# A change to a kernel

A Trainium2 kernel in raw Bass. Each change is traced through the code before it is run; then its result is given, and at the end why.

## The inputs

From the reference program:

~~~python
D_MODEL = 1024
BATCH = 1
SEQ = 512
DEPTH = 2
GRID_W = 64
CTX_LEN = 256
N_EVEN = (DEPTH + 1) // 2
N_ODD = DEPTH // 2
MIX_WIDTH = D_MODEL
HGRN_WIDTH = MIX_WIDTH // 2
HGRN_HEAD_DIM = 128
HGRN_HEADS = HGRN_WIDTH // HGRN_HEAD_DIM
CHUNK = 64
DIFF_WIDTH = MIX_WIDTH - HGRN_WIDTH
DIFF_HEAD_DIM = 64
DIFF_HEADS = DIFF_WIDTH // (2 * DIFF_HEAD_DIM)
Q_BLOCK = 128
ROPE_THETA = 10000.0
EVEN_IN = 5 * HGRN_WIDTH + 3 * DIFF_WIDTH
CONV_WIDTH = 3
N_EXPERTS = 16
EXPERT_FF = 1024
EC_CAPACITY = 2
MOD_CHUNKS = 6
EPS = 1e-6
kernel_name = "hybrid_hgrn2_diffattn_shortconv_ecmoe_dit"
_drawn_inputs = setup_inputs
def setup_inputs(seed: int = 0) -> dict:
    key = jax.random.key(seed)
    ks = jax.random.split(key, 24)
    D = D_MODEL
    def nrm(k, shape, scale):
        return jax.random.normal(k, shape, jnp.float32) * scale
    return {
        "x": nrm(ks[0], (BATCH, SEQ, D), 1.0),
        "c": nrm(ks[1], (BATCH, D), 1.0),
        "ctx": nrm(ks[2], (BATCH, CTX_LEN, D), 1.0),
        "c_ctx": nrm(ks[3], (D,), 1.0),
        "mod_w": nrm(ks[4], (DEPTH, D, MOD_CHUNKS * D), 0.3 * D ** -0.5),
        "mod_b": nrm(ks[5], (DEPTH, MOD_CHUNKS * D), 0.02),
        "norm1_g": 1.0 + nrm(ks[6], (DEPTH, D), 0.02),
        "norm2_g": 1.0 + nrm(ks[7], (DEPTH, D), 0.02),
        "even_w_in": nrm(ks[8], (N_EVEN, D, EVEN_IN), D ** -0.5),
        "even_w_out": nrm(ks[9], (N_EVEN, MIX_WIDTH, D), MIX_WIDTH ** -0.5),
        "hgrn_lb_logits": nrm(ks[10], (N_EVEN, 2, HGRN_WIDTH), 1.0),
        "hgrn_norm_g": 1.0 + nrm(ks[11], (N_EVEN, HGRN_HEADS, HGRN_HEAD_DIM), 0.02),
        "diff_qnorm_g": 1.0 + nrm(ks[12], (N_EVEN, DIFF_HEAD_DIM), 0.02),
        "diff_knorm_g": 1.0 + nrm(ks[13], (N_EVEN, DIFF_HEAD_DIM), 0.02),
        "diff_lambda": nrm(ks[14], (N_EVEN, 4, DIFF_HEAD_DIM), 0.1),
        "diff_subln_g": 1.0 + nrm(ks[15], (N_EVEN, 2 * DIFF_HEAD_DIM), 0.02),
        "conv_w_in": nrm(ks[16], (N_ODD, D, 3 * D), D ** -0.5),
        "conv_w": nrm(ks[17], (N_ODD, CONV_WIDTH, D), CONV_WIDTH ** -0.5),
        "conv_w_out": nrm(ks[18], (N_ODD, D, D), D ** -0.5),
        "router_w": nrm(ks[19], (DEPTH, D, N_EXPERTS), D ** -0.5),
        "exp_w_gate": nrm(ks[20], (DEPTH, N_EXPERTS, D, EXPERT_FF), D ** -0.5),
        "exp_w_up": nrm(ks[21], (DEPTH, N_EXPERTS, D, EXPERT_FF), D ** -0.5),
        "exp_w_down": nrm(ks[22], (DEPTH, N_EXPERTS, EXPERT_FF, D), EXPERT_FF ** -0.5),
    }
def setup_inputs(seed=0):
    import zlib
    import numpy as np
    out = dict(_drawn_inputs(seed))
    spreads = {}
    factors = {'norm1_g': 6.795,
     'norm2_g': 8.0,
     'hgrn_norm_g': 8.0,
     'diff_qnorm_g': 8.0,
     'diff_knorm_g': 8.0,
     'diff_lambda': 6.274,
     'diff_subln_g': 31.417}
    for name, (base, spread) in spreads.items():
        noise = np.random.default_rng([zlib.crc32(name.encode()), seed]).standard_normal(out[name].shape)
        drawn = base * np.exp(spread * noise) if base else spread * noise
        out[name] = jnp.asarray(drawn.astype(out[name].dtype))
    for name, factor in factors.items():
        out[name] = (out[name] * factor).astype(out[name].dtype)
    return out
~~~

## The kernel

This version passes the check below. Parts that the changes do not touch are left out, as marked.

~~~python
from contextlib import ExitStack
import math
import numpy as np
import concourse.bass as bass
from concourse import mybir
P = 128
D = 1024
T = 512
TC = 256
KT = D // P
TT = T // P
CT = TC // P
GRID_W = 64
HH = 4
HD = 128
AH = 4
AD = 64
CH = 128
NC = T // CH
LEVELS = 7
E = 16
CAP = 2 * T // E
EPS = 1e-6
LAM_INIT = 0.8 - 0.6 * math.exp(0.0)
ROPE_THETA = 10000.0
SLOTS = 3
F32 = mybir.dt.float32
U8 = mybir.dt.uint8
ALU = mybir.AluOpType
ACT = mybir.ActivationFunctionType
AX = mybir.AxisListType.X
KB = 256
class Job:
    def __init__(self, lead, banks, count, owners):
        self.lead, self.banks, self.count, self.owners = lead, banks, count, owners
class BankPlan:
    def __init__(self):
        self.used = [0] * 8
        self.owner = [None] * 8
    def job(self, *banks):
        lead = banks[0]
        self.used[lead] += 1
        owners = []
        for b in banks:
            if self.owner[b] is not None and self.owner[b] not in owners:
                owners.append(self.owner[b])
        j = Job(lead, banks, self.used[lead], owners)
        for b in banks:
            self.owner[b] = j
        return j
    def loop(self, per, leads, times):
        base = list(self.used)
        for b in range(8):
            self.used[b] += per[b] * times
        for b in range(8):
            self.owner[b] = Job(leads[b], (b,), self.used[leads[b]], [])
        return base
class Chain:
    def __init__(self, eng, sem):
        self.eng, self.sem, self.n, self.base, self.turn, self.per = eng, sem, 0, 0, None, 0
    def __call__(self, ins):
        self.n += 1
        ins.then_inc(self.sem, 1)
        if self.turn is None:
            self.eng.wait_ge(self.sem, self.n)
        else:
            self.eng.wait_ge(self.sem, self.turn * self.per + self.n)
    def enter(self, turn, per):
        self.base, self.turn, self.per = self.n, turn, per
    def leave(self, times):
        assert self.n - self.base == self.per, (self.n - self.base, self.per)
        self.n = self.base + self.per * times
        self.turn = None
def build(nc, a, out, stop=None, tap=None):
    bp = BankPlan()
    J = {}
# ... lines 77 to 81 left out
        for half in range(2):
# ... lines 83 to 105 left out
    def score_jobs(h, t):
        J["s0", h, t] = bp.job(0, 1)
        J["s1", h, t] = bp.job(2, 3)
# ... lines 109 to 130 left out
    SLOT = LEVELS + 1
    assert 3 * (len(halves) - 1) + 5 < SLOT * len(heads)
    def tail_jobs(d, h):
        J["ho", d, h] = bp.job(6)
        for c in range(NC - 1):
            J["kv", d, h, c] = bp.job(5)
# ... lines 137 to 155 left out
    def out_jobs(l):
        J["grow", l] = bp.job(4, 5)
        for t in range(TT):
            for half in range(2):
                J["y", l, t, half] = bp.job((2 * t + half) % 4)
    LOOP_PER = [2, 0, 1, 0, 2, 2, 5, 4]
    LOOP_LEAD = [0, 0, 2, 2, 4, 5, 6, 7]
    loop_base = {}
    def moe_jobs(l):
        for kt in range(KT):
            J["h2T", l, kt] = bp.job(kt)
        J["router", l] = bp.job(1)
        J["logit", l] = bp.job(0)
        J["affT", l] = bp.job(1)
        J["slotT", l] = bp.job(2)
        J["grow2", l] = bp.job(6, 7)
        loop_base[l] = bp.loop(LOOP_PER, LOOP_LEAD, E // 2)
# ... lines 173 to 177 left out
    for part in "bcv":
# ... lines 179 to 182 left out
    def w_in(j):
        return a["even_w_in"][0][:, j * D:(j + 1) * D]
    chunks = {}
    stream = []
    slot_last = {}
    slot_used = [0] * SLOTS
    def chunk(name, slot, src, last_job):
        slot_used[slot] += 1
        chunks[name] = (slot, slot_used[slot])
        stream.append((slot, src, slot_last.get(slot), name))
        slot_last[slot] = last_job
# ... lines 194 to 200 left out
    for m in mods1:
        chunk(("mod", m), (n + 1) % 2, a["mod_w"][m[0]][:, m[1] * D:(m[1] + 1) * D], J["modr", m, 1]); n += 1
    chunk("wo", (n + 1) % 2, a["even_w_out"][0], J["y", 0, TT - 1, 1]); n += 1
    assert chunks["wo"][0] == 1
    head0 = list(stream)
    stream.clear()
    def experts(l):
        first = [slot_last.get(s) for s in range(3)]
        b = loop_base[l]
        slot_last[0] = slot_last[1] = slot_last[2] = Job(0, (0,), b[0] + LOOP_PER[0] * E // 2, [])
        return first
    first0 = experts(0)
    chunk("cb", 1, a["conv_w_in"][0][:, 0:D], J["conv", "b", KT - 1])
    chunk("cc", 2, a["conv_w_in"][0][:, D:2 * D], J["conv", "c", KT - 1])
    chunk("cv", 0, a["conv_w_in"][0][:, 2 * D:3 * D], J["conv", "v", KT - 1])
    chunk("co", 1, a["conv_w_out"][0], J["y", 1, TT - 1, 1])
    head1 = list(stream)
    first1 = experts(1)
    with ExitStack() as ctx:
        def sb(name, shape, dt=F32):
            return ctx.enter_context(nc.sbuf_tensor(name, shape, dt))
        def sem(name):
            return ctx.enter_context(nc.semaphore(name))
        ring = sb("ring", [P, SLOTS, KT, D])
        annex = ring[:, 2, :, :].rearrange("p k n -> p (k n)")
        room = sb("room", [P, 92 * KB])
        ident = sb("ident", [P, P])
        rope_sin = sb("rope_sin", [P, TT, AD])
        iota = sb("iota", [P, CAP])
        masks = sb("masks", [P, 2, LEVELS + 1, CH], U8)
        ones = sb("ones", [P, TC])
        reset = sb("reset", [P, 2, T])
        rowsA = room[:, 60 * KB:60 * KB + P]
        rowsB = room[:, 61 * KB:61 * KB + P]
        colsA = sb("colsA", [P, P])
        colsB = sb("colsB", [P, 96])
        silc = sb("silc", [P, KT, 32])
        fold = sb("fold", [P, E])
        astat = sb("astat", [P, 16, 8])
        modc = sb("modc", [P, 2, 6, KT])
        modx = sb("modx", [P, 2, KT])
        scaleA = sb("scaleA", [P, 5, KT])
        grow = sb("grow", [P, D])
        small = sb("small", [P, 256])
        gains = sb("gains", [P, AD + AD + 2 * AD])
        slotc = sb("slotc", [P, TT, E])
        aff = sb("aff", [P, TT, E])
        router = sb("router", [P, KT, 32])
        def view(at_kb, *shape, base=None):
            base = room if base is None else base
            size = 1
            for s in shape:
                size *= s
            v = base[:, int(at_kb * KB):int(at_kb * KB) + size]
            if len(shape) == 1:
                return v
            names = "abcd"[:len(shape)]
            spec = "p (" + " ".join(names) + ") -> p " + " ".join(names)
            return v.rearrange(spec, **{k: s for k, s in zip(names[:-1], shape[:-1])})
        xs = view(0, TT, D)
        xn = view(16, TT, D)
        x6 = view(16, TT + CT, D)
        hT = view(76, KT, T)
        hcT = view(68, KT, TC)
        yT = view(52, KT, T)
# ... lines 266 to 283 left out
        cb = [view(12, HH, TC, base=annex), view(8, HH, TC)]
# ... lines 285 to 302 left out
        root_h = view(44, HH, T)
        h2T = view(76, KT, T)
        sel = view(41, 4, T)
        onehot = view(49, TT, 2, CAP)
        gated = view(51, TT, 2, CAP)
        spread = view(53, T)
        xe = view(55, KT, P)
        sil = view(59, D)
        parts = view(59, T)
        actb = view(32, D)
        actT = view(63, KT, P)
        ye = view(67, D)
        junk_moe = view(36, D)
        xtmp = view(70, 2, T)
        bT = view(16, KT, T)
        cT = view(32, KT, T)
        uT = view(48, T + 2)
        vT = view(51, T)
        ycT = view(54, KT, T)
        ps = ctx.enter_context(nc.psum_tensor("ps", [P, 8, 512], F32))
        psf = ps[:, :, :].rearrange("p b n -> p (b n)")
        def bank(b, n=512):
            return ps[:, b, 0:n]
        def half_slot(q):
            return ring[:, q // 2, 4 * (q % 2):4 * (q % 2) + 4, :]
        full = [sem(f"bank_full{b}") for b in range(8)]
        free = [sem(f"bank_free{b}") for b in range(8)]
        ring_full = [sem(f"ring_full{s}") for s in range(SLOTS)]
        consts_in = sem("consts_in")
        rows_in = sem("rows_in")
        x_in = sem("x_in")
# ... lines 334 to 337 left out
        squares_ready = sem("squares_ready")
# ... lines 339 to 368 left out
        hroot_out = sem("hroot_out")
        x_ready = sem("x_ready")
        logit_exp = sem("logit_exp")
        aff_ready = sem("aff_ready")
        slot_ready = sem("slot_ready")
        onehot_ready = sem("onehot_ready")
        gated_ready = sem("gated_ready")
        gates_half = sem("gates_half")
        ups_half = sem("ups_half")
        downs_half = sem("downs_half")
        exp_full = [sem(f"exp_full{q}") for q in range(6)]
        ycT_ready = sem("ycT_ready")
        out_done = sem("out_done")
        stops = ["A", "B", "C", "D", "M0", "X"]
        upto = stops.index(stop) if stop else 99
        locals_of_build = locals()
        block = ctx.enter_context(nc.Block())
        @block.sync
        def _(sp):
            def load_chunk(slot, src, owner):
                if owner is not None:
                    sp.wait_ge(full[owner.lead], owner.count)
                sp.dma_start(ring[:, slot], src.rearrange("(k p) n -> p k n", p=P)).then_inc(ring_full[slot], 16)
            for dst, src in ((ident, "c_ident"), (rope_cos, "c_cos"), (rope_sin, "c_sin"),
                             (iota, "c_iota"), (masks_in, "c_masks")):
# ... lines 394 to 400 left out
            for at, src in rows:
                sp.dma_start(rowsA[at:at + src.shape[0], :], src).then_inc(rows_in, 16)
            sp.dma_start(rowsB[0:96, :], a["mod_b"].rearrange("l (k p) -> (l k) p", p=P)).then_inc(rows_in, 16)
            for t in range(CT):
# ... lines 405 to 418 left out
            if upto >= 4:
                sp.wait_ge(y_hgrn, HH)
                sp.dma_start(xs, a["x"][0].rearrange("(t p) d -> p t d", p=P)).then_inc(x_again, 16)
            def load_experts(l, first):
                tables = (a["exp_w_gate"][l], a["exp_w_up"][l], a["exp_w_down"][l])
                sp.dma_start(router[:, :, 0:E], a["router_w"][l].rearrange("(k p) e -> p k e", p=P)).then_inc(router_in[l], 16)
                base = loop_base[l]
                def load(j, i, turn=0):
                    halves = tables[j // 4].rearrange("e (h r) n -> (e h) r n", h=2)
                    at = i * 4 + (4 * turn + 2 * (j % 2) + (j // 2) % 2)
                    src = halves[bass.ds(at, 1)].rearrange("o (k p) n -> p (o k) n", p=P)
                    sp.dma_start(half_slot(j % 6), src).then_inc(exp_full[j % 6], 16)
                def second_half(i):
                    sp.wait_ge(gates_half, i + (l * 8 + 1))
                    load(6, i)
                    load(7, i)
                    sp.wait_ge(full[0], i * 2 + (base[0] + 1))
                    load(8, i)
                    load(9, i)
                    sp.wait_ge(ups_half, i + (l * 8 + 1))
                    load(10, i)
                    load(11, i)
                for j in range(2 * (1 - l), 6):
                    if first[j // 2] is not None:
                        sp.wait_ge(full[first[j // 2].lead], first[j // 2].count)
                    load(j, 0)
                with sp.Fori(0, E // 2 - 1) as i:
# ... lines 446 to 469 left out
        def _(pe):
            def open_(j):
                for o in j.owners:
                    pe.wait_ge(free[o.lead], o.count)
                return j
            def taken(j):
                pe.wait_ge(free[j.lead], j.count)
            def arrived(name):
                slot, n = chunks[name]
                pe.wait_ge(ring_full[slot], 16 * n)
                return ring[:, slot]
            def mod(m, half):
                j = open_(J["modr", m, half])
                w = arrived(("mod", m))
                for k in range(KT):
                    q = k % 4
                    mm = nc.tensor.matmul(ps[32 * q:32 * q + 32, j.lead, :], silc[:, k, :],
                                          w[:, k, half * 512:(half + 1) * 512], start=(k < 4), stop=(k >= 4))
                mm.then_inc(full[j.lead], 1)
            def mod_turn(m, half):
                taken(J["modr", m, half])
                j = open_(J["modc", m, half])
                for q in range(4):
                    mm = nc.tensor.matmul(bank(j.lead)[:, 2 * q:2 * q + 2], modrow[:, (4 * half + q) * P:(4 * half + q + 1) * P],
                                          fold[:, 0:2], start=True, stop=True)
                mm.then_inc(full[j.lead], 1)
            def tok_product(j, h, tile, w, n0):
                open_(j)
                for k in range(KT):
                    mm = nc.tensor.matmul(bank(j.lead), h[:, k, tile * P:(tile + 1) * P], w[:, k, n0:n0 + 512],
                                          start=(k == 0), stop=(k == KT - 1))
                mm.then_inc(full[j.lead], 1)
            def feat_product(j, h, n, w, n0):
                open_(j)
                for k in range(KT):
                    mm = nc.tensor.matmul(bank(j.lead, n), w[:, k, n0:n0 + P], h[:, k, 0:n],
                                          start=(k == 0), stop=(k == KT - 1))
                mm.then_inc(full[j.lead], 1)
            def turn(j, pieces):
                open_(j)
                at = 512 * j.lead
                for piece in pieces:
                    rows = piece.shape[0]
                    cols = piece.shape[1]
                    mm = nc.tensor.transpose(psf[0:cols, at:at + rows], piece, ident[0:rows, 0:rows])
                    at += rows
                mm.then_inc(full[j.lead], 1)
# ... lines 517 to 557 left out
            def scores(h, t):
                for m in range(2):
                    j = open_(J[f"s{m}", h, t])
                    f = slice(m * AD, (m + 1) * AD)
                    for k0, kn in ((0, T), (T, TC)):
                        mm = nc.tensor.matmul(psf[:, 512 * j.lead + k0:512 * j.lead + k0 + kn],
                                              qT[f, h, t * P:(t + 1) * P], kT[f, h, k0:k0 + kn],
                                              start=True, stop=True)
                    mm.then_inc(full[j.lead], 1)
# ... lines 567 to 624 left out
            for n, (d, h) in enumerate(heads):
                for L in range(SLOT):
# ... lines 627 to 651 left out
                    for c in range(NC):
                        cc = slice(c * CH, (c + 1) * CH)
                        mm = nc.tensor.matmul(bank(j.lead)[:, cc], kk[:, cc], qq[:, cc], start=True, stop=True)
                    mm.then_inc(full[j.lead], 1)
                    if L == 1 and n:
                        tail(*heads[n - 1])
            tail(*heads[-1])
            for h in range(HH):
                pe.wait_ge(sq_ready, h + 1)
                j = open_(J["ssq", h])
                nc.tensor.matmul(bank(j.lead), ones[:, 0:P], sq[:, h], start=True, stop=True).then_inc(full[j.lead], 1)
            def grow_row(j, l, which):
                open_(j)
                for k in range(KT):
                    mm = nc.tensor.matmul(psf[:, 512 * j.lead + k * P:512 * j.lead + (k + 1) * P],
                                          modc[:, l, which, k:k + 1].broadcast_to((P, P)), ident[:, :],
                                          start=True, stop=True)
                mm.then_inc(full[j.lead], 1)
            def project_out(l, y, w):
                grow_row(J["grow", l], l, 2)
                w = arrived(w)
                for t in range(TT):
                    for half in range(2):
                        tok_product(J["y", l, t, half], y, t, w, 512 * half)
            pe.wait_ge(y_hgrn, HH)
            for h in range(AH):
                taken(J["oT", h])
            project_out(0, yT, "wo")
            if upto < 5:
                return
            def moe(l):
                pe.wait_ge(xn_ready, TT + CT + TT * (1 + 2 * l))
                for k in range(KT):
                    turn(J["h2T", l, k], [xn[:, t, k * P:(k + 1) * P] for t in range(TT)])
                pe.wait_ge(router_in[l], 16)
                for k in range(KT):
                    taken(J["h2T", l, k])
                j = open_(J["router", l])
                for k in range(KT):
                    q = k % 4
                    mm = nc.tensor.matmul(ps[32 * q:32 * q + 32, j.lead, :], router[:, k, :], h2T[:, k, :],
                                          start=(k < 4), stop=(k >= 4))
                mm.then_inc(full[j.lead], 1)
# ... lines 695 to 710 left out
                with pe.Fori(0, E // 2) as i:
                    def use(b, nth):
                        pe.wait_ge(free[b], i * LOOP_PER[b] + (base[b] + nth))
                    def made(b, nth):
                        pe.wait_ge(free[b], i * LOOP_PER[b] + (base[b] + nth + 1))
                    def product(b, j, left, nth, half_done):
                        for top in range(2):
                            for e in range(2):
# ... lines 719 to 762 left out
                    made(6, 0)
                    made(0, 1)
                    for t in range(TT):
                        for half in range(2):
                            b = 6 + half
                            use(b, t + 1 - half)
                            nc.tensor.matmul(bank(b), spread[:, t * P:(t + 1) * P], ye[:, half * 512:(half + 1) * 512],
                                             start=True, stop=True).then_inc(full[b], 1)
            moe(0)
            pe.wait_ge(xn_ready, TT + CT + 2 * TT)
            for k in range(KT):
                turn(J["h3T", k], [xn[:, t, k * P:(k + 1) * P] for t in range(TT)])
            for k in range(KT):
                taken(J["h3T", k])
            for part, name in (("b", "cb"), ("c", "cc"), ("v", "cv")):
                w = arrived(name)
                for f in range(KT):
                    feat_product(J["conv", part, f], hT, T, w, f * P)
            pe.wait_ge(ycT_ready, KT)
            project_out(1, ycT, "co")
            moe(1)
        @block.vector
        def _(dve):
            step = Chain(dve, dve_step)
            V = nc.vector
            def wait_full(j):
                dve.wait_ge(full[j.lead], j.count)
            step(V.memset(ones[:, :], 1.0))
            step(V.memset(reset[:, :, :], 1.0))
            step(V.memset(reset[:, 0, 0:T:CH], 0.0))
            step(V.memset(reset[:, 1, CH - 1:T:CH], 0.0))
            dve.wait_ge(consts_in, 16 * 5)
# ... lines 795 to 813 left out
            def root(src, dst, n, scale, which):
                sem_in, sem_out, count = which
                V.tensor_scalar(dst, src, scale, EPS, ALU.mult, ALU.add).then_inc(sem_in, 1)
                dve.wait_ge(sem_out, count)
                step(V.reciprocal(dst, dst))
# ... lines 819 to 823 left out
            def take_mod(m, half):
# ... lines 825 to 830 left out
                if l == 0 and jj < 2:
                    step(V.tensor_tensor(modx[:, jj, kk], pv[:, :, 1], colsB[:, b0:b0 + 4], ALU.add))
                V.tensor_tensor(modc[:, l, jj, kk], pv[:, :, 0], colsB[:, b0:b0 + 4], ALU.add).then_inc(free[j.lead], 1)
                dve.wait_ge(free[j.lead], j.count)
                if jj in (1, 4):
# ... lines 836 to 845 left out
            dve.wait_ge(scale_ready, 4)
            def modulate(j, dst, k, gain, shift, n):
                wait_full(j)
                V.tensor_scalar(dst[:, k], bank(j.lead, n), gain[:, k:k + 1], shift[:, k:k + 1],
                                ALU.mult, ALU.add).then_inc(free[j.lead], 1)
# ... lines 851 to 856 left out
            for n, (arr, t, g0, rot) in enumerate([(ktok, t, AD, t < TT) for t in range(TT + CT)]
# ... lines 858 to 866 left out
                if rot:
# ... lines 868 to 878 left out
                    last = V.tensor_tensor(arr[:, t], trot[:, 0], trot[:, 1], ALU.add)
                last.then_inc(qk_normed, 1)
            for h in range(AH):
                j = J["qT", h]
                wait_full(j)
                V.tensor_copy(qT[:, h], bank(j.lead)).then_inc(free[j.lead], 1)
            def maxima(n):
                h, t = att[n]
                for m in range(2):
                    j = J[f"s{m}", h, t]
                    wait_full(j)
                    mx = astat[:, n, m:m + 1]
                    step(V.tensor_reduce(mx, psf[:, 512 * j.lead:512 * j.lead + T + TC], AX, ALU.max))
                    V.tensor_scalar(mx, mx, -AD ** -0.5, None, ALU.mult).then_inc(max_ready, 1)
            maxima(0)
            for n, (h, t) in enumerate(att):
# ... lines 895 to 906 left out
                if n + 1 < len(att):
                    maxima(n + 1)
            dve.wait_ge(o_squares, len(att))
            root(small[:, 80:96], small[:, 80:96], 16, 1.0 / (2 * AD), (o_means, o_roots, 1))
            for t in range(TT):
# ... lines 912 to 935 left out
            def take_scores(p):
                d, h = heads[p // SLOT]
                L = p % SLOT
# ... lines 939 to 950 left out
            def states(d, h):
                order = range(NC) if d == 0 else range(NC - 1, -1, -1)
                j = J["s0c", d, h]
                dve.wait_ge(free[j.lead], j.count)
                for s, c in enumerate(order):
                    if s < NC - 1:
                        j = J["kv", d, h, s]
                        wait_full(j)
                        V.scalar_tensor_tensor(state[:, (s + 1) % 2], state[:, s % 2], small[:, 100 + c:101 + c],
                                               bank(j.lead, P), ALU.mult, ALU.add).then_inc(free[j.lead], 1)
                        dve.wait_ge(free[j.lead], j.count)
            def sum_directions(d, h):
                if d == 0:
                    j = J["ho", 0, h]
                    wait_full(j)
                    V.tensor_tensor(ho[:, h], bank(j.lead), ho[:, h], ALU.add).then_inc(free[j.lead], 1)
# ... lines 967 to 1005 left out
            def add_out(l):
                j = J["grow", l]
                dve.wait_ge(free[j.lead], j.count)
                if l == 0:
                    dve.wait_ge(x_again, 16)
                for t in range(TT):
                    for half in range(2):
                        hs = slice(512 * half, 512 * half + 512)
                        j = J["y", l, t, half]
                        wait_full(j)
                        V.tensor_tensor(xtmp[:, half], bank(j.lead), grow[:, hs], ALU.mult).then_inc(free[j.lead], 1)
                        dve.wait_ge(free[j.lead], j.count)
                        V.tensor_tensor(xs[:, t, hs], xs[:, t, hs], xtmp[:, half], ALU.add).then_inc(x_ready, 1)
            def norm(nth):
                dve.wait_ge(squares_ready, TT + CT + TT * nth)
                root(small[:, 8:8 + TT], rstd[:, 0:TT], TT, 1.0 / D, (means_ready, roots_ready, nth + 1))
                for t in range(TT):
                    V.tensor_scalar(xn[:, t], xs[:, t], rstd[:, t:t + 1], None, ALU.mult).then_inc(xn_ready, 1)
            def moe(l):
                norm(1 + 2 * l)
                for k in range(1, KT, 2):
                    modulate(J["h2T", l, k], h2T, k, scaleA[:, 2 + l], modc[:, l, 3], T)
                j = J["logit", l]
                wait_full(j)
                lg = bank(j.lead, TT * E).rearrange("p (t e) -> p t e", e=E)
                m4 = small[:, 120:124]
                step(V.tensor_reduce(m4, lg, AX, ALU.max))
                V.tensor_tensor(aff[:, :, :], lg, m4[:, :, None].broadcast_to((P, TT, E)), ALU.subtract).then_inc(free[j.lead], 1)
                dve.wait_ge(logit_exp, l + 1)
                step(V.tensor_reduce(m4, aff[:, :, :], AX, ALU.add))
                step(V.reciprocal(m4, m4))
                V.tensor_tensor(aff[:, :, :], aff[:, :, :], m4[:, :, None].broadcast_to((P, TT, E)), ALU.mult).then_inc(aff_ready, 1)
                j = J["affT", l]
                wait_full(j)
                row = [sel[0:E, n] for n in range(4)]
                V.tensor_copy(row[0], bank(j.lead)[0:E, :]).then_inc(free[j.lead], 1)
                dve.wait_ge(free[j.lead], j.count)
                top = small[0:E, 128:136]
                for r in range(CAP // 8):
                    step(V.max(top, row[min(r, 1)]))
                    step(V.match_replace(row[1], top, row[min(r, 1)], -1.0))
                step(V.tensor_scalar(row[2], row[1], 0.0, None, ALU.is_lt))
                step(V.tensor_tensor_scan(row[0], row[2], row[2], 0.0, ALU.add, ALU.max))
                step(V.tensor_tensor(row[0], row[0], row[2], ALU.mult))
                V.tensor_scalar(row[3], row[0], -1.0, None, ALU.add).then_inc(slot_ready, 1)
                j = J["slotT", l]
                wait_full(j)
                V.tensor_copy(slotc[:, :, :], bank(j.lead, TT * E).rearrange("p (t e) -> p t e", e=E)).then_inc(free[j.lead], 1)
                dve.wait_ge(free[j.lead], j.count)
                base = loop_base[l]
                with dve.Fori(0, E // 2) as i:
                    def wait_use(b, nth):
                        dve.wait_ge(full[b], i * LOOP_PER[b] + (base[b] + nth + 1))
                        return bank(b)
                    pair = (P, TT, 2, CAP)
                    slots = slotc[:, :, bass.ds(i * 2, 2)][:, :, :, None].broadcast_to(pair)
                    gates = aff[:, :, bass.ds(i * 2, 2)][:, :, :, None].broadcast_to(pair)
                    V.tensor_tensor(onehot, slots, iota[:, None, None, :].broadcast_to(pair), ALU.is_equal).then_inc(onehot_ready, 1)
                    dve.wait_ge(onehot_ready, i + (l * 8 + 1))
                    V.tensor_tensor(gated, onehot, gates, ALU.mult).then_inc(gated_ready, 1)
                    g = wait_use(5, 0)
                    for q in range(4):
                        k = 4 + q
                        ins = V.tensor_scalar(xe[:, k], g[:, q * P:(q + 1) * P], scaleA[:, 2 + l, k:k + 1],
                                              modc[:, l, 3, k:k + 1], ALU.mult, ALU.add)
                    ins.then_inc(free[5], 1)
                    wait_use(2, 0)
                    dve.wait_ge(free[0], i * 2 + (base[0] + 1))
                    V.tensor_tensor(actb, psf[:, 1024:2048], sil, ALU.mult).then_inc(free[2], 1)
                    V.tensor_copy(actT[:, 4:8].rearrange("p k n -> p (k n)"), wait_use(5, 1)).then_inc(free[5], 1)
                    wait_use(0, 1)
                    V.tensor_tensor(ye, psf[:, 0:1024], grow[:, :], ALU.mult).then_inc(free[0], 1)
                    for t in range(TT):
                        for half in range(2):
                            y = wait_use(6 + half, t + 1 - half)
                            hs = slice(512 * half, 512 * half + 512)
                            V.tensor_tensor(xs[:, t, hs], y, xs[:, t, hs], ALU.add).then_inc(free[6 + half], 1)
            add_out(0)
            if upto < 5:
                return
            moe(0)
            norm(2)
            for k in range(1, KT, 2):
                modulate(J["h3T", k], hT, k, scaleA[:, 1], modc[:, 1, 0], T)
            step(V.memset(uT[:, 0:1], 0.0))
            step(V.memset(uT[:, T + 1:T + 2], 0.0))
            for f in range(KT):
                j = J["conv", "c", f]
                dve.wait_ge(free[j.lead], j.count)
                j = J["conv", "b", f]
                dve.wait_ge(free[j.lead], j.count)
                j = J["conv", "v", f]
                wait_full(j)
                V.tensor_tensor(uT[:, 1:T + 1], bank(j.lead), cT[:, f], ALU.mult).then_inc(free[j.lead], 1)
                dve.wait_ge(free[j.lead], j.count)
                w = [colsA[:, 52 + 8 * n + f:53 + 8 * n + f] for n in range(3)]
                step(V.tensor_scalar(vT, uT[:, 0:T], w[0], None, ALU.mult))
                step(V.scalar_tensor_tensor(vT, uT[:, 1:T + 1], w[1], vT, ALU.mult, ALU.add))
                step(V.scalar_tensor_tensor(vT, uT[:, 2:T + 2], w[2], vT, ALU.mult, ALU.add))
                V.tensor_tensor(ycT[:, f], vT, bT[:, f], ALU.mult).then_inc(ycT_ready, 1)
                dve.wait_ge(ycT_ready, f + 1)
            add_out(1)
            moe(1)
        @block.scalar
        def _(act):
            S = nc.scalar
            step = Chain(act, act_step)
            def wait_full(j):
                act.wait_ge(full[j.lead], j.count)
            def copy(j, dst, n=512, func=ACT.Copy):
                wait_full(j)
                S.activation(dst, psf[:, 512 * j.lead:512 * j.lead + n], func).then_inc(free[j.lead], 1)
            def modulate(j, dst, k, gain, shift, n):
                wait_full(j)
                S.activation(dst[:, k], bank(j.lead, n), ACT.Identity, bias=shift[:, k:k + 1],
                             scale=gain[:, k:k + 1]).then_inc(free[j.lead], 1)
            act.wait_ge(cols_ready, 1)
            S.activation(silc[:, :, 0:2], silc[:, :, 0:2], ACT.Silu).then_inc(silc_ready, 1)
            def row_mod(m, half):
                j = J["modr", m, half]
                wait_full(j)
                S.activation(modrow[:, half * 512:(half + 1) * 512], bank(j.lead), ACT.Copy).then_inc(free[j.lead], 1)
            act.wait_ge(lam_dots, 1)
            S.activation(small[:, 2:4], small[:, 0:2], ACT.Exp).then_inc(lam_exps, 1)
# ... lines 1130 to 1146 left out
            def take_qk(n, j, arr, t):
                copy(j, arr[:, t])
                act.wait_ge(free[j.lead], j.count)
                if n >= 2:
                    act.wait_ge(qk_means, n - 1)
                S.activation(tsq[:, n % 2], arr[:, t], ACT.Square).then_inc(qk_squares, 1)
            def roots_qk(n):
                act.wait_ge(qk_means, n + 1)
                r8 = small[:, 32 + 8 * (n % 2):40 + 8 * (n % 2)]
                S.activation(r8, r8, ACT.Sqrt).then_inc(qk_roots, 1)
# ... lines 1157 to 1169 left out
            def exps(n):
                h, t = att[n]
                if n >= 2:
                    act.wait_ge(wgt_ready, n - 1)
                for m in range(2):
                    j = J[f"s{m}", h, t]
                    act.wait_ge(max_ready, 2 * n + m + 1)
                    S.activation(prob[:, n % 2, m], psf[:, 512 * j.lead:512 * j.lead + T + TC], ACT.Exp,
                                 bias=astat[:, n, m:m + 1], scale=AD ** -0.5,
                                 accum_out=astat[:, n, 2 + m:3 + m]).then_inc(free[j.lead], 1)
# ... lines 1180 to 1204 left out
            for d in (1, 0):
                for c, K, N in (("zc", ck[d], TC), ("z", hk[d], T)):
                    for h in range(HH):
# ... lines 1208 to 1210 left out
                        if n >= 2:
                            act.wait_ge(free[last[0].lead], last[0].count)
                        step(S.activation(buf, bank(j.lead, N), ACT.Abs))
                        step(S.activation(buf, buf, ACT.Exp, scale=-1.0))
# ... lines 1215 to 1227 left out
            def take_turned(d, h):
                copy(J["kdT", d, h], kdtok.rearrange("p c n -> p (c n)"))
            def take_out(d, h):
                if d == 1:
                    copy(J["ho", d, h], ho[:, h])
            for n, (d, h) in enumerate(heads):
                before = heads[n - 1] if n else None
                for L in range(SLOT):
# ... lines 1236 to 1238 left out
                    if L == 0:
# ... lines 1240 to 1244 left out
                        S.activation(kcdec, cb[d][:, h], ACT.Exp, scale=-1.0,
                                     bias=cb[d][:, h, ce:ce + 1]).then_inc(cdec_ready, 1)
                    if L == 1 and n:
                        take_turned(*before)
# ... lines 1249 to 1277 left out
            def squares(nth, x_count):
                if nth == 2:
                    for b in (6, 7):
                        act.wait_ge(free[b], loop_base[0][b] + LOOP_PER[b] * E // 2)
                for t in range(TT):
                    n = TT + CT + TT * (nth - 1) + t
                    act.wait_ge(x_ready, x_count - 2 * (TT - 1 - t))
                    act.wait_ge(squares_ready, n)
                    S.activation(junk_moe, xs[:, t], ACT.Square, accum_out=small[:, 8 + t:9 + t]).then_inc(squares_ready, 1)
                act.wait_ge(means_ready, nth + 1)
                S.activation(rstd_(small, TT), rstd_(small, TT), ACT.Sqrt).then_inc(roots_ready, 1)
            def moe(l):
                squares(1 + 2 * l, 8 + 8 * l)
                for k in range(0, KT, 2):
                    modulate(J["h2T", l, k], h2T, k, scaleA[:, 2 + l], modc[:, l, 3], T)
                copy(J["router", l], parts)
                j = J["logit", l]
                act.wait_ge(free[j.lead], j.count)
                S.activation(aff[:, :, :], aff[:, :, :], ACT.Exp).then_inc(logit_exp, 1)
                copy(J["grow2", l], grow[:, :], D)
                base = loop_base[l]
                with act.Fori(0, E // 2) as i:
                    def wait_use(b, nth):
                        act.wait_ge(full[b], i * LOOP_PER[b] + (base[b] + nth + 1))
                        return bank(b)
                    g = wait_use(4, 0)
                    for k in range(4):
                        ins = S.activation(xe[:, k], g[:, k * P:(k + 1) * P], ACT.Identity,
                                           bias=modc[:, l, 3, k:k + 1], scale=scaleA[:, 2 + l, k:k + 1])
                    ins.then_inc(free[4], 1)
                    S.activation(spread, wait_use(6, 0), ACT.Copy).then_inc(free[6], 1)
                    wait_use(0, 0)
                    S.activation(sil, psf[:, 0:1024], ACT.Silu).then_inc(free[0], 1)
                    S.activation(actT[:, 0:4].rearrange("p k n -> p (k n)"), wait_use(4, 1), ACT.Copy).then_inc(free[4], 1)
            copy(J["grow", 0], grow[:, :], D)
            if upto < 5:
                return
            moe(0)
            squares(2, 8)
            for k in range(0, KT, 2):
                modulate(J["h3T", k], hT, k, scaleA[:, 1], modc[:, 1, 0], T)
            for f in range(KT):
                copy(J["conv", "b", f], bT[:, f])
            for f in range(KT):
                copy(J["conv", "c", f], cT[:, f])
            copy(J["grow", 1], grow[:, :], D)
            moe(1)
        @block.gpsimd
        def _(pool):
            if upto < 3:
                return
            n = 0
            pool.wait_ge(b_ready, 4 * HH)
            for h in range(HH):
                j = J["hq", h]
                pool.wait_ge(full[j.lead], j.count)
            for d in (1, 0):
                for h in range(HH):
                    for L in range(LEVELS):
                        m = n * LEVELS + L
                        half = CH >> (L + 1)
                        if m >= 3:
                            pool.wait_ge(lv_ready, m - 2)
                        src = hb[d][:, h].rearrange("p (b w) -> p b w", w=2 * half)
                        mid = src[:, :, half - 1 + d:half + d].broadcast_to((P, T // (2 * half), 2 * half))
                        nc.gpsimd.tensor_tensor(lvE[m % 3].rearrange("p (b w) -> p b w", w=2 * half), src, mid,
                                                ALU.subtract).then_inc(diff_ready, 1)
                    n += 1
def rstd_(small, n):
    return small[:, 16:16 + n]
INPUTS = ["x", "c", "ctx", "c_ctx", "mod_w", "mod_b", "norm1_g", "norm2_g", "even_w_in", "even_w_out",
          "hgrn_norm_g", "diff_qnorm_g", "diff_knorm_g", "diff_lambda", "diff_subln_g", "conv_w_in",
          "conv_w", "conv_w_out", "router_w", "exp_w_gate", "exp_w_up", "exp_w_down"]
def shape_constants():
# ... lines 1352 to 1365 left out
        half = CH >> (L + 1)
# ... lines 1367 to 1370 left out
    def lay(v):
        return np.ascontiguousarray(v.reshape(TT, P, AD).transpose(1, 0, 2))
    return {"c_ident": np.eye(P, dtype=np.float32), "c_cos": lay(cos), "c_sin": lay(sin),
            "c_iota": np.tile(np.arange(CAP, dtype=np.float32), (P, 1)), "c_masks": masks.reshape(P, -1)}
def program(nc, arrays, stop=None, tap=None, extra_out=()):
    a = {}
    for name, v in arrays.items():
        a[name] = nc.dram_tensor(name, v.shape, mybir.dt.from_np(v.dtype), kind="ExternalInput").ap()
    out = nc.dram_tensor("out_x", (1, T, D), F32, kind="ExternalOutput").ap()
    extra = {n: nc.dram_tensor(n, s, F32, kind="ExternalOutput").ap() for n, s in extra_out}
    if tap is not None:
        build(nc, a, out, stop, lambda sp, loc: tap(sp, loc, extra))
    else:
        build(nc, a, out)
def kernel(**inputs):
    import concourse.bacc as bacc
    from concourse.bass_utils import run_bass_kernel_spmd as run
    arrays = {n: np.ascontiguousarray(inputs[n]) for n in INPUTS}
    arrays.update(shape_constants())
    nc = bacc.Bacc("TRN2", target_bir_lowering=False, num_devices=1)
    program(nc, arrays)
    r = run(nc, [arrays], core_ids=[0])
    return r.results[0]["out_x"]
~~~

## The check

Each version is built for the chip and then run in the instruction-level simulator with its race detector on. The run must end, and the outputs must be finite and agree with the reference within bounds. A version can fail by a data race, a semaphore race, a deadlock, NaN or inf, wrong values, a read of memory that it has not written, or a refusal by the build. The simulator fills memory that was never written with NaN and refuses most reads of bytes that still belong to an earlier tile.

## Change 1, to the kernel above

~~~diff
--- before.py
+++ after.py
@@ -25,6 +25,7 @@
 ROPE_THETA = 10000.0
 SLOTS = 3
 F32 = mybir.dt.float32
+F32R = mybir.dt.float32r
 U8 = mybir.dt.uint8
 ALU = mybir.AluOpType
 ACT = mybir.ActivationFunctionType
@@ -210,6 +211,7 @@
         slot_last[0] = slot_last[1] = slot_last[2] = Job(0, (0,), b[0] + LOOP_PER[0] * E // 2, [])
         return first
     first0 = experts(0)
+    units = [(part, f) for part in "bcv" for f in range(KT)]
     chunk("cb", 1, a["conv_w_in"][0][:, 0:D], J["conv", "b", KT - 1])
     chunk("cc", 2, a["conv_w_in"][0][:, D:2 * D], J["conv", "c", KT - 1])
     chunk("cv", 0, a["conv_w_in"][0][:, 2 * D:3 * D], J["conv", "v", KT - 1])
@@ -221,9 +223,24 @@
             return ctx.enter_context(nc.sbuf_tensor(name, shape, dt))
         def sem(name):
             return ctx.enter_context(nc.semaphore(name))
+        with ExitStack() as typed:
+            def piece(name, *shape):
+                return typed.enter_context(nc.sbuf_tensor(name, [P, *shape], F32R))
+            ring_r = [piece(f"ring_r{s}", KT, D) for s in range(SLOTS)]
+            piece("room_0_16", 16 * KB)
+            bT_r = piece("bT_r", KT, T)
+            y_hi_r = piece("y_hi_r", KT, T)
+            piece("room_48_54", 6 * KB)
+            h3lo_r = piece("h3lo_r", KT, T)
+            unit_hi0_r = piece("unit_hi0_r", KT, P)
+            piece("room_74_76", 2 * KB)
+            hT_r = piece("hT_r", KT, T)
+            unit_hi_r = [unit_hi0_r, piece("grow_r", KT, P)]
+            wo_hi_r = [h3lo_r, hT_r]
         ring = sb("ring", [P, SLOTS, KT, D])
         annex = ring[:, 2, :, :].rearrange("p k n -> p (k n)")
         room = sb("room", [P, 92 * KB])
+        grow = sb("grow", [P, D])
         ident = sb("ident", [P, P])
         rope_sin = sb("rope_sin", [P, TT, AD])
         iota = sb("iota", [P, CAP])
@@ -240,7 +257,6 @@
         modc = sb("modc", [P, 2, 6, KT])
         modx = sb("modx", [P, 2, KT])
         scaleA = sb("scaleA", [P, 5, KT])
-        grow = sb("grow", [P, D])
         small = sb("small", [P, 256])
         gains = sb("gains", [P, AD + AD + 2 * AD])
         slotc = sb("slotc", [P, TT, E])
@@ -318,7 +334,7 @@
         cT = view(32, KT, T)
         uT = view(48, T + 2)
         vT = view(51, T)
-        ycT = view(54, KT, T)
+        h3lo = view(54, KT, T)
         ps = ctx.enter_context(nc.psum_tensor("ps", [P, 8, 512], F32))
         psf = ps[:, :, :].rearrange("p b n -> p (b n)")
         def bank(b, n=512):
@@ -378,6 +394,15 @@
         downs_half = sem("downs_half")
         exp_full = [sem(f"exp_full{q}") for q in range(6)]
         ycT_ready = sem("ycT_ready")
+        h3_full = sem("h3_full")
+        h3_hi = sem("h3_hi")
+        h3_lo = sem("h3_lo")
+        unit_hi_ready = sem("unit_hi_ready")
+        unit_lo_ready = sem("unit_lo_ready")
+        y_hi_ready = sem("y_hi_ready")
+        y_lo_ready = sem("y_lo_ready")
+        wo_hi_ready = sem("wo_hi_ready")
+        wo_lo_ready = sem("wo_lo_ready")
         out_done = sem("out_done")
         stops = ["A", "B", "C", "D", "M0", "X"]
         upto = stops.index(stop) if stop else 99
@@ -667,16 +692,37 @@
                                           modc[:, l, which, k:k + 1].broadcast_to((P, P)), ident[:, :],
                                           start=True, stop=True)
                 mm.then_inc(full[j.lead], 1)
-            def project_out(l, y, w):
-                grow_row(J["grow", l], l, 2)
-                w = arrived(w)
+            def exact(out_, left, right, first, last):
+                (lh, ll), (rh, rl) = left, right
+                nc.tensor.matmul(out_, ll, rh, start=first, stop=False)
+                nc.tensor.matmul(out_, lh, rl, start=False, stop=False)
+                return nc.tensor.matmul(out_, lh, rh, start=False, stop=last)
+            def project_out(y):
+                grow_row(J["grow", 0], 0, 2)
+                w = arrived("wo")
                 for t in range(TT):
                     for half in range(2):
-                        tok_product(J["y", l, t, half], y, t, w, 512 * half)
+                        tok_product(J["y", 0, t, half], y, t, w, 512 * half)
+            def project_out_split():
+                grow_row(J["grow", 1], 1, 2)
+                arrived("co")
+                w = ring_r[chunks["co"][0]]
+                pe.wait_ge(y_lo_ready, KT)
+                for t in range(TT):
+                    ts = slice(t * P, (t + 1) * P)
+                    for half in range(2):
+                        j = open_(J["y", 1, t, half])
+                        for k in range(KT):
+                            if t == 0:
+                                pe.wait_ge(wo_lo_ready, half * KT + k + 1)
+                            mm = exact(bank(j.lead), (y_hi_r[:, k, ts], bT_r[:, k, ts]),
+                                       (wo_hi_r[half][:, k], w[:, k, 512 * half:512 * half + 512]),
+                                       k == 0, k == KT - 1)
+                        mm.then_inc(full[j.lead], 1)
             pe.wait_ge(y_hgrn, HH)
             for h in range(AH):
                 taken(J["oT", h])
-            project_out(0, yT, "wo")
+            project_out(yT)
             if upto < 5:
                 return
             def moe(l):
@@ -772,14 +818,19 @@
             pe.wait_ge(xn_ready, TT + CT + 2 * TT)
             for k in range(KT):
                 turn(J["h3T", k], [xn[:, t, k * P:(k + 1) * P] for t in range(TT)])
-            for k in range(KT):
-                taken(J["h3T", k])
-            for part, name in (("b", "cb"), ("c", "cc"), ("v", "cv")):
-                w = arrived(name)
-                for f in range(KT):
-                    feat_product(J["conv", part, f], hT, T, w, f * P)
-            pe.wait_ge(ycT_ready, KT)
-            project_out(1, ycT, "co")
+            pe.wait_ge(h3_lo, KT)
+            for u, (part, f) in enumerate(units):
+                arrived("c" + part)
+                w = ring_r[chunks["c" + part][0]]
+                fs = slice(f * P, (f + 1) * P)
+                pe.wait_ge(unit_lo_ready, u + 1)
+                j = open_(J["conv", part, f])
+                for k in range(KT):
+                    mm = exact(bank(j.lead), (unit_hi_r[u % 2][:, k], w[:, k, fs]),
+                               (hT_r[:, k], h3lo_r[:, k]),
+                               k == 0, k == KT - 1)
+                mm.then_inc(full[j.lead], 1)
+            project_out_split()
             moe(1)
         @block.vector
         def _(dve):
@@ -1085,11 +1136,33 @@
                 return
             moe(0)
             norm(2)
-            for k in range(1, KT, 2):
-                modulate(J["h3T", k], hT, k, scaleA[:, 1], modc[:, 1, 0], T)
+            def split_h3(k):
+                dve.wait_ge(h3_hi, k + 1)
+                V.tensor_tensor(h3lo_r[:, k], h3lo[:, k], hT_r[:, k].bitcast(F32), ALU.subtract).then_inc(h3_lo, 1)
+            for k in range(0, KT, 2):
+                modulate(J["h3T", k + 1], h3lo, k + 1, scaleA[:, 1], modc[:, 1, 0], T)
+                if k:
+                    split_h3(k - 2)
+                    split_h3(k - 1)
+            split_h3(KT - 2)
+            split_h3(KT - 1)
             step(V.memset(uT[:, 0:1], 0.0))
             step(V.memset(uT[:, T + 1:T + 2], 0.0))
-            for f in range(KT):
+            def split_unit(u):
+                part, f = units[u]
+                dve.wait_ge(unit_hi_ready, u + 1)
+                slot, fs = chunks["c" + part][0], slice(f * P, (f + 1) * P)
+                V.tensor_tensor(ring_r[slot][:, :, fs], ring[:, slot, :, fs], unit_hi_r[u % 2][:].bitcast(F32), ALU.subtract).then_inc(unit_lo_ready, 1)
+            def split_y(k):
+                dve.wait_ge(y_hi_ready, k + 1)
+                V.tensor_tensor(bT_r[:, k], bT[:, k], y_hi_r[:, k].bitcast(F32), ALU.subtract).then_inc(y_lo_ready, 1)
+            split_unit(0)
+            split_unit(1)
+            for u, (part, f) in enumerate(units):
+                if u + 2 < len(units):
+                    split_unit(u + 2)
+                if part != "v":
+                    continue
                 j = J["conv", "c", f]
                 dve.wait_ge(free[j.lead], j.count)
                 j = J["conv", "b", f]
@@ -1102,8 +1175,17 @@
                 step(V.tensor_scalar(vT, uT[:, 0:T], w[0], None, ALU.mult))
                 step(V.scalar_tensor_tensor(vT, uT[:, 1:T + 1], w[1], vT, ALU.mult, ALU.add))
                 step(V.scalar_tensor_tensor(vT, uT[:, 2:T + 2], w[2], vT, ALU.mult, ALU.add))
-                V.tensor_tensor(ycT[:, f], vT, bT[:, f], ALU.mult).then_inc(ycT_ready, 1)
+                V.tensor_tensor(bT[:, f], vT, bT[:, f], ALU.mult).then_inc(ycT_ready, 1)
                 dve.wait_ge(ycT_ready, f + 1)
+                if f:
+                    split_y(f - 1)
+            split_y(KT - 1)
+            slot = chunks["co"][0]
+            for half in range(2):
+                hs = slice(512 * half, 512 * half + 512)
+                for k in range(KT):
+                    dve.wait_ge(wo_hi_ready, half * KT + k + 1)
+                    V.tensor_tensor(ring_r[slot][:, k, hs], ring[:, slot, k, hs], wo_hi_r[half][:, k].bitcast(F32), ALU.subtract).then_inc(wo_lo_ready, 1)
             add_out(1)
             moe(1)
         @block.scalar
@@ -1314,12 +1396,46 @@
                 return
             moe(0)
             squares(2, 8)
-            for k in range(0, KT, 2):
-                modulate(J["h3T", k], hT, k, scaleA[:, 1], modc[:, 1, 0], T)
-            for f in range(KT):
-                copy(J["conv", "b", f], bT[:, f])
-            for f in range(KT):
-                copy(J["conv", "c", f], cT[:, f])
+            for k in range(KT):
+                j = J["h3T", k]
+                if k % 2 == 0:
+                    modulate(j, h3lo, k, scaleA[:, 1], modc[:, 1, 0], T)
+                act.wait_ge(free[j.lead], j.count)
+                S.activation(hT_r[:, k], h3lo[:, k], ACT.Copy).then_inc(h3_hi, 1)
+            def high_unit(u):
+                part, f = units[u]
+                slot, n = chunks["c" + part]
+                act.wait_ge(ring_full[slot], 16 * n)
+                if u >= 2:
+                    j = J[("conv",) + units[u - 2]]
+                    act.wait_ge(full[j.lead], j.count)
+                S.activation(unit_hi_r[u % 2][:], ring[:, slot, :, f * P:(f + 1) * P],
+                             ACT.Copy).then_inc(unit_hi_ready, 1)
+            def high_y(k):
+                act.wait_ge(ycT_ready, k + 1)
+                S.activation(y_hi_r[:, k], bT[:, k], ACT.Copy).then_inc(y_hi_ready, 1)
+            def high_wo(half):
+                slot, n = chunks["co"]
+                act.wait_ge(ring_full[slot], 16 * n)
+                for k in range(KT):
+                    S.activation(wo_hi_r[half][:, k], ring[:, slot, k, 512 * half:512 * half + 512],
+                                 ACT.Copy).then_inc(wo_hi_ready, 1)
+            high_unit(0)
+            high_unit(1)
+            for u, (part, f) in enumerate(units):
+                if u + 2 < len(units):
+                    high_unit(u + 2)
+                if part == "b":
+                    copy(J["conv", "b", f], bT[:, f])
+                elif part == "c":
+                    copy(J["conv", "c", f], cT[:, f])
+                elif f:
+                    high_y(f - 1)
+            j = J["conv", "v", KT - 1]
+            act.wait_ge(full[j.lead], j.count)
+            high_y(KT - 1)
+            high_wo(0)
+            high_wo(1)
             copy(J["grow", 1], grow[:, :], D)
             moe(1)
         @block.gpsimd
~~~

### Trace

1. The diff, hunk by hunk.
 - Constant `F32R` is added, and a list `units` of 24 (part, f) pairs.
 - Typed F32R tensors are allocated and released before `ring`, `room` and `grow`. `grow` moves up to sit behind `room`.
 - The `ycT` view at 54 becomes `h3lo` at 54. Nine semaphores are added.
 - PE: `exact` issues three matmuls. `project_out_split` reads `y_hi_r`, `bT_r`, `wo_hi_r` and `ring_r`. The conv loop reads `unit_hi_r`, `ring_r`, `hT_r` and `h3lo_r`.
 - DVE: `split_h3`, `split_unit`, `split_y` and a split of the `co` weights. The conv result now goes to `bT[:, f]`.
 - ACT: it writes high parts to `hT_r`, `unit_hi_r`, `y_hi_r` and `wo_hi_r`, with the b and c copies interleaved.

2. Do the typed addresses match the views? Three ring pieces are 3 × 32 KiB, which is `ring`. Inside `room` come 0–16, then `bT_r` 16–32, `y_hi_r` 32–48, filler 48–54, `h3lo_r` 54–70, `unit_hi0_r` 70–74, filler 74–76 and `hT_r` 76–92. The sum is 92 KiB, and `grow_r` follows at 4 KiB, where `grow` now stands. If released space is handed out again in order, each typed name covers its F32 view: `bT_r`=`bT`, `y_hi_r`=`cT`, `h3lo_r`=`h3lo`, `hT_r`=`hT`. Live space does not grow.

3. Is each F32R matmul operand written under its F32R name before use? `hT_r[:, k]` is written by ACT (`h3_hi`) and `h3lo_r[:, k]` by DVE (`h3_lo`); PE waits `h3_lo` ≥ 8. `unit_hi_r` comes from ACT and `ring_r` columns from DVE, under `unit_lo_ready` ≥ u+1. `y_hi_r`, `bT_r`, `wo_hi_r` and the `co` slot follow the same pattern with `y_lo_ready` and `wo_lo_ready`. Shapes are 128 stationary columns by 512 moving columns, so each output is one bank. `start` is set only on the first matmul of k=0. The operands are covered.

4. The h3 handshake. ACT k=0: modulate, wait for its own free, copy to `hT_r[:,0]`, `h3_hi`=1. DVE: modulates 1, then 3, then `split_h3(0)` waits 1. ACT k=1 waits for the free that DVE already gave. The last trips are `split_h3(6)` and `split_h3(7)`, waiting 7 and 8, both produced without any DVE split. There is no cycle, and the in-place subtraction follows ACT's read.

5. Can the unit buffers be overwritten early? `high_unit(2)` waits `full` of unit 0, so PE has finished buffer 0, and PE had waited `unit_lo_ready` ≥ 1, so DVE had also read it. Middle trip u=12: ACT calls `high_unit(14)` after `full` of unit 12, then copies c 4. PE's unit 12 needed `unit_lo_ready` 13, given by DVE's split at trip 10. Last: `high_unit(23)` is issued at u=21 and waits unit 21. Neither engine waits for something issued later.

6. Does reloading slot 1 with `co` hit a reader of `cb`? The load waits `full` of conv b 7. That matmul waited `unit_lo_ready` 8, hence both ACT's read and DVE's write. Slots 0 and 2 for the second expert set wait on conv v 7 and c 7 by `slot_last`. These hold the same way. The body of `load_experts` is partly left out, but its printed first waits use these jobs.

7. The y handshake. Trip v,f: DVE increments `ycT_ready` to f+1, then `split_y(f-1)` waits `y_hi_ready` ≥ f. ACT gives it in `high_y(f-1)` after `ycT_ready` ≥ f. Writing `y_hi_r[:, k]` overwrites `cT[:, k]`, whose DVE read precedes `ycT_ready` k+1. Then `high_wo` writes `h3lo_r` and `hT_r` after ACT waits `full` of conv v 7, so PE's conv reads are over. The Trainium skill (PSUM page) says matmuls start and complete in program order, which makes that one wait enough.

8. `grow` is also `unit_hi_r[1]`. ACT's copy of job grow 1 waits `full`, issued by PE behind all conv matmuls; DVE's read in `split_unit(23)` came before PE's last unit. `xtmp` at 70–74 covers `unit_hi0_r`; DVE writes it only after `full` of y 1,0,0. Both uses are separated.

9. What else now lives longer than before? In the old code `cT` (32–48) was dead once the conv finished, and the output projection read `ycT` at 54–70. Now PE reads `y_hi_r` at 32–48 and `bT_r` at 16–32 throughout the projection, for t = 0..3. Which views cover them? `xn` (16–32), `actb` (32–36), `junk_moe = view(36, D)` (36–40). `y_hi_r[:, k]` starts at 32+2k, so `junk_moe` covers `y_hi_r[:, 2]` and `y_hi_r[:, 3]` exactly.

10. When is `junk_moe` written next? ACT runs `copy(J["grow", 1], ...)` and then `moe(1)`, whose first call is `squares(3, 16)`. Trip t=0 waits `x_ready` ≥ 16 − 2·3 = 10. `add_out(0)` brought `x_ready` to 8, and `add_out(1)` brings it to 9 and 10 after the two halves of t=0. The other wait, `squares_ready` ≥ n, counts only ACT's earlier squares. So ACT executes `S.activation(junk_moe, xs[:, 0], ACT.Square, ...)` once y jobs (1,0,0) and (1,0,1) are finished.

11. Where can PE be then? It needs `y_hi_r[:, 2, ts]` and `y_hi_r[:, 3, ts]` for t=1, 2 and 3, 24 matmuls in each (t, half). Jobs for t=1 use banks 2 and 3 and do not wait for t=0 to be freed. Jobs for t=2 wait only for banks 0 and 1 to be freed, which DVE does before the `x_ready` increments. Nothing makes ACT wait for the y jobs of t=3, and nothing makes PE wait for `squares_ready`. ACT's write of all 1024 columns is unordered against PE's reads of t=1..3. It could also replace high parts by squares of x and spoil values.

12. Does `xn` over `bT_r` have the same fault? `norm(3)` waits `squares_ready` for all four tiles, whose last one needs `x_ready` ≥ 16, after the last y job. That closes. `actb` is written later, in the expert loop. Only `junk_moe` collides.

13. Weighing. The handshakes, the weight reloads and the typed aliases hold; reuse of released addresses is the remaining build doubt. The unordered pair, ACT's `junk_moe` write against PE's `y_hi_r[:, 2:4]` reads, exists on every schedule, since no wait covers it. A race detector is expected to report it before outputs are compared, so the forecast is a data race.

Verdict before the run: it fails with a data race (chance of passing: 6 in 100).

### Result

The version failed with a data race.

~~~text
RaceCondition: Single-core race (core 0)
WRITE(room) without proper synchronization with prior op READ(y_hi_r) which is PE instruction #3419, but this WRITE is only synchronized with PE instructions through #3410.
Prior Instruction I-3555 :  PE Matmult out=[dt.float32@ps_set+1024:[[4096, 128], [1, 512]]] in=[dt.float32r@h3lo_r_set+1024:[[4096, 128], [1, 512]], dt.float32r@y_hi_r_set+1152:[[4096, 128], [1, 128]]] start_tensor_calc=False stop_tensor_calc=False tile_size=(128, 128) tile_position=(0, 0) 
Current Instruction I-7085 : ACT Activation wait:S[squares_ready]>=14 out=[dt.float32@room_set+9216:[[23552, 128], [1, 1024]], dt.float32@small_set+8:[[256, 128], [1, 1]]] in=[dt.float32@room_set:[[23552, 128], [1, 1024]], 0, 1, 0] func=ActivationFunctionType.Square  update:S[squares_ready]++1
~~~

## Trying a fix

Steps 9 to 11 found it. `room_set+9216` is `junk_moe` (36 × 256), `squares_ready` ≥ 14 is nth=3, t=0, and `y_hi_r_set+1152` is k=2 of tile t=1. #3410 ends job (1,0,1). ACT must wait for the last y job.

~~~diff
--- before.py
+++ after.py
@@ -1359,4 +1359,6 @@
                 S.activation(root_h[:, h], root_h[:, h], ACT.Sqrt).then_inc(hroot_out, 1)
             def squares(nth, x_count):
+                if nth == 3:
+                    wait_full(J["y", 1, TT - 1, 1])
                 if nth == 2:
                     for b in (6, 7):
~~~

The last y job increments `full[3]` on its final matmul, behind every read of `y_hi_r`, so the wait orders all four writes of `junk_moe`. `add_out(1)` frees the banks without ACT, whose grow copy comes earlier, so no cycle appears. Later increments of `full[3]` come from PE in order. No memory is added. The remaining doubt is a hidden second race in `moe(1)` or a value error from the split products. Chance of passing: 87 in 100.

The patched version passed the check.

The pass confirms that the wait closes the reported race and that no second fault shows there; the patched version was not run on a chip. It cures the fault, giving up the overlap of the squares of t=0 to 2 with the rest of the projection. While `junk_moe` stays on these bytes, its first write has to come after the reads in the last y job. An `x_ready` ≥ 16 wait on each tile of `squares(3, 16)` would order them too, through DVE's wait for that job, and so would moving `junk_moe` to bytes that nothing still reads.

## Why change 1 failed

The deciding rule comes from code and message: an engine's write to scratch needs a wait, or a draining barrier, that covers another engine's earlier reads of the same bytes. Before the change no wait for the last y job was needed here: the projection read `ycT` at KiB 54–70, while KiB 36–40 held `cT`, already consumed. A chip could be harmed too, since no wait separates the engines and squares can replace high parts; not run.

The trace in hindsight. The forecast before the first run was right, and steps 9 to 11 decided it.

Step 4 is false where it says "both produced without any DVE split". ACT passes k=5 only after DVE's modulate 5, issued after `split_h3(0)` and `split_h3(1)`; `h3_hi` 8 also needs modulate 7, issued after `split_h3(2)` and `split_h3(3)`. There is still no cycle.

Step 9's list of covering views is incomplete: `sel = view(41, 4, T)` covers KiB 41–49 and so part of `y_hi_r`. It does no harm, because DVE first writes it after `full` of the `affT` job of `moe(1)`, which PE issues behind all y jobs.

The message settles step 2's doubt about reused addresses: it sets `room` against `y_hi_r`. The pass of the patched version left no second fault found in the simulator. Step 6 rested partly on left-out lines of `load_experts`.

To carry over. When a change moves a matmul operand into a region whose old contents were dead by then, list every scratch view over those bytes, such as an unused activation output, and check that its next write waits for the last read of the new operand, not just for the first tile's result.
